# A change to a kernel

A Trainium2 kernel in raw Bass. Each change is traced through the code before it is run; then its result is given, and at the end why.

## The inputs

From the reference program:

~~~python
D_MODEL = 1024
BATCH = 1
SEQ = 1024
DEPTH = 1
DEC_BATCH = 8
DEC_SEQ = 16
PAST_LEN = 256
CHUNK = 64
HEAD_DIM = 64
D_MIX = D_MODEL
D_FOX = D_MIX // 4
H_FOX = D_FOX // HEAD_DIM
D_BAND = D_MIX // 4
H_BAND = D_BAND // HEAD_DIM
D_LRU = D_MIX // 2
LRU_BLOCKS = 8
LRU_BW = D_LRU // LRU_BLOCKS
LRU_CONV = 4
RGLRU_C = 8.0
BAND_PREV = 8
BAND_LEN = (BAND_PREV + 1) * CHUNK
BAND_KEEP = BAND_PREV * CHUNK
REL_CLIP = 128
N_REL = REL_CLIP + CHUNK
D_FF = 3 * D_MODEL
FFN_CONV = 3
FOX_QBLOCK = 128
RMS_EPS = 1e-6
NEG_INF = -1e30
ATTN_SCALE = HEAD_DIM ** -0.5
SPLIT_SIZES = (D_FOX, D_FOX, D_FOX, H_FOX, D_LRU, D_LRU, D_BAND, D_BAND, D_BAND)
N_IN = 3 * D_FOX + H_FOX + 2 * D_LRU + 3 * D_BAND
kernel_name = 'hybrid_streaming_encoder_step'
~~~

The reference program's inputs, by name, type and shape:

~~~text
x_prompt: float32 [1, 1024, 1024]
x_sample: float32 [8, 16, 1024]
cache_fox_k: float32 [1, 8, 256, 4, 64]
cache_fox_v: float32 [1, 8, 256, 4, 64]
cache_fox_logf: float32 [1, 8, 256, 4]
cache_band_k: float32 [1, 8, 256, 4, 64]
cache_band_v: float32 [1, 8, 256, 4, 64]
state_lru_h: float32 [1, 8, 512]
state_lru_conv: float32 [1, 8, 3, 512]
state_ffn_conv: float32 [1, 8, 2, 3072]
norm_g: float32 [1, 4, 1024]
w_in: float32 [1, 1024, 2564]
b_forget: float32 [1, 4]
lru_conv_w: float32 [1, 4, 512]
lru_conv_b: float32 [1, 512]
lru_wa: float32 [1, 8, 64, 64]
lru_ba: float32 [1, 512]
lru_wx: float32 [1, 8, 64, 64]
lru_bx: float32 [1, 512]
lru_lambda: float32 [1, 512]
rel_bias: float32 [1, 4, 192]
w_out: float32 [1, 1024, 1024]
w_up: float32 [1, 1024, 6144]
ffn_conv_w: float32 [1, 3, 3072]
ffn_conv_b: float32 [1, 3072]
w_down: float32 [1, 3072, 1024]
~~~

## The kernel

This version passes the check below. Parts that the changes do not touch are left out, as marked.

~~~python
import itertools
from contextlib import ExitStack
import concourse.bass as bass
from concourse import mybir
F32 = mybir.dt.float32
F32R = mybir.dt.float32r
BF16 = mybir.dt.bfloat16
ALU = mybir.AluOpType
ACT = mybir.ActivationFunctionType
AX = mybir.AxisListType
P = 128
D = 1024
KD = D // P
SEQ = 1024
NPT = SEQ // P
NS, TS = 8, 16
T = SEQ + NS * TS
NT = T // P
CW = T // 3
# ... lines 20 to 27 left out
FT = DFF // P
PW = CW
KH = KD // 2
NSTEPS_D = 3 * FT
NREL = 192
BANDW = 640
# ... lines 34 to 37 left out
SK = PAST + TS
# ... lines 39 to 41 left out
FH = FCONV - 1
FPAD = FH + SEQ + NS * (FH + TS)
FW = FPAD - FH
# ... lines 45 to 68 left out
    for j, after in enumerate(GATES_AFTER):
# ... lines 70 to 97 left out
STEPS = attention_steps()
# ... lines 99 to 111 left out
W_OUT_ORDER = (8, 4, 1, 2, 5, 0, 3, 6, 7)
# ... lines 113 to 151 left out
B_CHAIN, B_P2, B_P3, B_P5, B_CG, B_P4, B_CV = 0, 1, 2, 3, 4, 6, 7
GATE, S2, S1, S4, S3, VAL = range(1, 7)
# ... lines 154 to 160 left out
        self.eng, self.sem, self.base, self.n = eng, sem, 0, 0
# ... lines 162 to 165 left out
def encoder_step(nc, i, o):
    with ExitStack() as ctx:
        def sb(name, shape, dt=F32, stack=ctx):
            return stack.enter_context(nc.sbuf_tensor(name, shape, dt))
        def sem(name):
            return ctx.enter_context(nc.semaphore(name))
# ... lines 172 to 177 left out
        stat = sb("stat", [P, 320])
        logf = sb("logf", [P, NT, H])
        with ExitStack() as s:
            act_hi = sb("act_hi", [P, KD, T], F32R, s)
            act_lo = sb("act_lo", [P, KD, T], F32R, s)
# ... lines 183 to 199 left out
        with ExitStack() as s:
# ... lines 201 to 203 left out
        with ExitStack() as s:
            w_hi = sb("w_hi", [P, 3, 2048], F32R, s)
            w_lo = sb("w_lo", [P, 3, 2048], F32R, s)
        with ExitStack() as s:
            cache_k_low = sb("cache_k_low", [P, NS // 2, 2, DH], F32, s)
            cum_b = sb("cum_b", [P, H, SEQ], F32, s)
# ... lines 210 to 222 stand in the diff
        def raw_half(r):
            return raw_all[:, 1040 * (r % 2):1040 * (r % 2 + 1)] if r // 2 == FV else raw[:, r % 2, :]
        with ExitStack() as s:
            x_in = sb("x_in", [P, 3, D], F32, s)
            y_in = sb("y_in", [P, 2, D], F32, s)
# ... lines 228 to 239 stand in the diff
            xpad = sb("xpad", [P, LPAD], F32, s)
            xconv = sb("xconv", [P, LW], F32, s)
            gate_r = sb("gate_r", [P, LW], F32, s)
            gate_i = sb("gate_i", [P, LW], F32, s)
            stage = sb("stage", [P, 2, 3, DH], F32, s)
        with ExitStack() as s:
# ... lines 246 to 252 left out
        with ExitStack() as s:
            sb("probs_gap", [P, 2 * 2048], F32, s)
            early_hi = sb("early_hi", [P, KD, P], F32R, s)
            early_lo = sb("early_lo", [P, KD, P], F32R, s)
        with ExitStack() as s:
            wx_hi = sb("wx_hi", [P, 2048], F32R, s)
            wx_lo = sb("wx_lo", [P, 2048], F32R, s)
            y2 = sb("y2", [P, D], F32, s)
            x1 = sb("x1", [P, D], F32, s)
            x_res = sb("x_res", [P, D], F32, s)
# ... lines 263 to 268 stand in the diff
        cache_cum = probs_t[0:H * NS, 1, 0:PAST]
        new_cum = probs_t[0:H, 1, PAST:PAST + P]
        rel_rows = k_rows[:, 0:6, :].rearrange("p a b -> p (a b)").rearrange("p (h c) -> p h c", h=H)
        state_rows = probs_t[:, 1, 512:1024]
        PS = ctx.enter_context(nc.psum_tensor("PS", [P, 8, 512], F32))
# ... lines 274 to 277 left out
        f_dram = nc.dram_tensor("f_scratch", [DFF, T], F32, kind="Internal").ap()
# ... lines 279 to 304 left out
        EPSC = 32
        RMIN, RSUM, RINV = 34, 38, 42
        SS1, SS2, SS3 = 48, 57, 66
# ... lines 308 to 320 left out
        dve_step = sem("dve_step")
# ... lines 322 to 326 left out
        lo_ready = sem("lo_ready")
# ... lines 328 to 380 left out
        mixed = sem("mixed")
        mix_sq = sem("mix_sq")
        x1_ready = sem("x1_ready")
        x1_sq = sem("x1_sq")
        y2_ready = sem("y2_ready")
        y2_turned = sem("y2_turned")
        x1_stored = sem("x1_stored")
        h2_hi = sem("h2_hi")
        h2_lo = sem("h2_lo")
        t2_ready = sem("t2_ready")
        t4_ready = sem("t4_ready")
        t_hi_ready = sem("t_hi_ready")
        t_lo_ready = sem("t_lo_ready")
# ... lines 394 to 399 stand in the diff
        cg_done = sem("cg_done")
        p6_done = sem("p6_done")
        p5_done = sem("p5_done")
        p3_done = sem("p3_done")
        p4_done = sem("p4_done")
        p7_done = sem("p7_done")
        cv_done = sem("cv_done")
        p1_done = sem("p1_done")
        p1_copied = sem("p1_copied")
# ... lines 409 to 419 left out
        dw_loaded = [sem("dw_loaded0"), sem("dw_loaded1")]
        f_loaded = [sem("f_loaded0"), sem("f_loaded1")]
        dw_hi_ready = sem("dw_hi_ready")
        f_hi_ready = sem("f_hi_ready")
        down_lo_ready = sem("down_lo_ready")
        step_done = sem("step_done")
# ... lines 426 to 439 left out
        MIX_AHEAD = 3
# ... lines 441 to 448 left out
        def mixed_banks(t):
            if t == 0:
                return 0
            return 6 if t % 2 == 0 else 2
# ... lines 453 to 476 left out
        def keys_of(n):
            st = STEPS[n]
            if st[0] == "kt":
                return kt_s[:, 2 * st[1]:2 * st[1] + 2, :, :].rearrange("p b t c -> p (b t c)"), 1024
# ... lines 481 to 504 stand in the diff
            assert NO % 2 == 1 and STEPS[n] == ("kf", n)
            if n < 2:
                return PS[:, (6, 4)[n]:(8, 6)[n], :].rearrange("p b c -> p (b c)")
# ... lines 508 to 513 left out
        def _(sp):
# ... lines 515 to 519 left out
            sp.dma_start(gains[:, 0, :], i["norm_g"][0, 0:1, :].to_broadcast([P, D])).then_inc(gain_loaded, 16)
# ... lines 521 to 524 left out
            def load_in(r):
                c0 = UNITS[r // 2][1]
                k0 = 4 * (r % 2)
# ... lines 528 to 550 left out
            for q in range(8):
                r = R_OUT + q
                h, k0 = q // 4, 2 * (q % 4)
# ... lines 554 to 566 left out
            def load_up_val(j, c0):
                sp.dma_start(raw[:, 1, :].rearrange("p (k c) -> p k c", k=KD),
                             w_up[:, c0].rearrange("(k p) c -> p k c", p=P)).then_inc(up_val_loaded, 16)
# ... lines 570 to 573 left out
            for t in range(NT):
                if t == 0:
                    sp.wait_ge(att_out_used, outputs_until(LAST["sb"]))
                else:
                    sp.wait_ge(x1_ready, t)
                sp.dma_start(x_res[:, :], rows_of(xp, xs, W_OUT_ORDER[t])).then_inc(res_loaded, 16)
            sp.wait_ge(y2_ready, NT)
            sp.dma_start(gains[:, 0, :], i["norm_g"][0, 3:4, :].to_broadcast([P, D])).then_inc(gain3_loaded, 16)
            def load_next_up(j):
                sp.wait_ge(up_lo_ready, j * 6 + GATE)
                sp.wait_ge(sums_ready, j * 4 + 4)
                load_up_gate(j + 1, bass.ds(j * P + P, P))
                sp.wait_ge(up_lo_ready, j * 6 + VAL)
                load_up_val(j + 1, bass.ds(j * P + (DFF + P), P))
            def store_f(j):
                sp.wait_ge(f_ready, j + 1)
                sp.dma_start(f_dram[bass.ds(j * P, P), :], f_out[:, :]).then_inc(f_stored, 16)
# ... lines 591 to 595 left out
            def load_down(n):
                tiles, k = divmod(n, FT)
                if n == 0:
                    sp.wait_ge(up_lo_ready, (FT - 1) * 6 + GATE)
                    sp.wait_ge(sums_ready, 4 * FT)
                elif n == 1:
                    sp.wait_ge(up_lo_ready, (FT - 1) * 6 + VAL)
# ... lines 603 to 610 stand in the diff
                  .then_inc(f_loaded[n % 2], 16)
            def store_y(t):
# ... lines 613 to 615 left out
            for n in range(NSTEPS_D):
# ... lines 617 to 619 left out
                if n == X1_BACK_AT[0]:
                    sp.wait_ge(x1_stored, 16 * NT)
# ... lines 622 to 632 left out
        def _(pool):
# ... lines 634 to 654 left out
            for slot, row, src in loads:
                pool.dma_start(chan_rows[row:row + src.shape[0], slot, :], src).then_inc(chan_loaded, 16)
# ... lines 657 to 744 left out
            def fourth_operand(t, n):
                pool.wait_ge(t2_ready, n + 1)
                left = mix[:, KH:KD, t * P:(t + 1) * P]
                pool.tensor_tensor(left, mix[:, KH:KD, PW + t * P:PW + (t + 1) * P], left, ALU.subtract)\
                    .then_inc(t4_ready, 1)
            made = 0
            def store_x1(t):
                pool.wait_ge(x1_ready, t + 1)
                pool.dma_start(rows_of(yp, ys, W_OUT_ORDER[t]), x1[:, :]).then_inc(x1_stored, 16)
            for t in range(NT - 1):
                store_x1(t)
                if t >= 1 and is_second(t - 1):
# ... lines 757 to 763 stand in the diff
                pool.tensor_tensor(sum_of("s1"), w21, w22, ALU.add).then_inc(sums_ready, 1)
                pool.wait_ge(sums_ready, j * 4 + 1)
# ... lines 766 to 775 stand in the diff
            pool.wait_ge(ffn_rows_ready, 6)
            pool.dma_start(o["ffn_conv_p"].rearrange("l b k c -> (l b k) c"), ffn_rows[0:FH, :]).then_inc(stored, 16)
# ... lines 778 to 780 left out
        def _(act):
            step = Chain(act, act_step)
            def norm_hi(t):
                act.wait_ge(x_turned, t + 1)
                act.activation(act_hi[:, :, t * P:(t + 1) * P], turned_x(t), ACT.Copy).then_inc(hi_ready, 1)
            def split_hi(r, dst):
                act.wait_ge(raw_loaded[r % 2], 16 * (r // 2 + 1))
                act.activation(dst, raw_half(r), ACT.Copy).then_inc(w_hi_ready, 1)
# ... lines 789 to 802 left out
            for t in range(NT):
# ... lines 804 to 807 left out
                step(act.activation(square0[:, :], x_in[:, t % 3, :], ACT.Square,
                                    accum_out=stat[:, SS0 + t:SS0 + t + 1]))
                act.activation(stat[:, RM0 + t:RM0 + t + 1], stat[:, SS0 + t:SS0 + t + 1], ACT.Sqrt,
                               scale=1.0 / D, bias=stat[:, EPSC:EPSC + 1]).then_inc(rms_ready, 1)
# ... lines 812 to 829 left out
            for n, (kind, u, j) in enumerate(OUTS):
# ... lines 831 to 833 left out
                elif kind == "x":
                    act.wait_ge(out_done, n + 1)
                    act.activation(mix[:, MIX_OF_X[j], :].rearrange("p (b c) -> p b c", b=3), banks[:, :, 0:CW],
                                   ACT.Copy).then_inc(out_used, 1)
# ... lines 838 to 850 left out
                elif kind in ("gate_r", "gate_i"):
# ... lines 852 to 859 left out
                    act.activation((gate_r, gate_i)[g][:, :].rearrange("p (b c) -> p b c", b=3),
                                   banks[:, :, 0:LW // 3], ACT.Sigmoid, bias=lru_const(5 + g, j)).then_inc(out_used, 1)
                    if g:
# ... lines 863 to 868 left out
                        act.activation(xpad[:, 0:LW], xpad[:, 0:LW], ACT.Sqrt).then_inc(root_ready, 1)
# ... lines 870 to 879 left out
                elif kind in ("fq", "bq"):
                    act.wait_ge(conv_ready, LT)
                    act.wait_ge(out_done, n + 1)
                    act.activation(mix[:, (0 if kind == "fq" else 6) + j, :].rearrange("p (b c) -> p b c", b=3),
                                   banks[:, :, 0:CW], ACT.Copy, scale=QS).then_inc(out_used, 1)
                    if kind == "fq" and j == 0:
                        act.wait_ge(state_turned, 1)
                        act.activation(state_rows[0:36, :], PS[0:36, 7, :], ACT.Copy).then_inc(rows_ready, 1)
# ... lines 888 to 913 left out
            def exponent(n):
# ... lines 915 to 917 left out
                act.activation(p_r, p_r, ACT.Exp, scale=-1.0, bias=stat[:, RMIN + r % 4:RMIN + r % 4 + 1],
                               accum_out=stat[:, RSUM + r % 4:RSUM + r % 4 + 1]).then_inc(exp_ready, 1)
# ... lines 920 to 925 left out
            def mix_hi(i):
                source, hi, _ = mix_parts(i)
                act.activation(hi, source, ACT.Copy).then_inc(hi_ready, 1)
# ... lines 929 to 936 left out
            for m in range(NUNIT):
# ... lines 938 to 947 left out
                if m == EARLY_HI_AT:
                    act.wait_ge(att_out_used, outputs_until(LAST["sb"]))
                    mix_hi(0)
                if m in OUT_SPLITS:
                    out_split(OUT_SPLITS.index(m))
            act.wait_ge(scores_ready, NSTEP)
            act.wait_ge(att_out, NOUT - 2)
            mix_hi(1)
            act.wait_ge(att_out_used, NOUT)
            for t in range(2, MIX_AHEAD):
                mix_hi(t)
            def part_hi(source, dst):
# ... lines 960 to 966 stand in the diff
            def val_hi(j):
# ... lines 968 to 973 stand in the diff
                act.wait_ge(y2_turned, i + 1)
                t = W_OUT_ORDER[i]
                c0, k0 = t * P, KH if is_right(t) else 0
                turned = PS[:, 4:6, :].rearrange("p b (k c) -> p (b k) c", c=P)
                if t < 6 and not is_second(i):
                    act.activation(mix[:, :, c0:c0 + P], turned, ACT.Copy)
                elif is_left(t):
                    act.activation(mix[:, KH:KD, c0:c0 + P], turned[:, KH:KD, :], ACT.Copy)
# ... lines 982 to 1015 stand in the diff
                act.activation(gate_pad[:, FH + SEQ:].rearrange("p (b c) -> p b c", b=NS)[:, :, FH:],
                               PS[:, B_CG, SEQ - 2 * PW:PW].rearrange("p (b c) -> p b c", b=NS), ACT.Copy)\
                    .then_inc(gate_evac, 1)
            def copy_p1(j):
                act.wait_ge(p1_done, j + 1)
                act.activation(gate_pad[:, FH:FH + PW], PS[:, B_CHAIN, 0:PW], ACT.Copy).then_inc(p1_copied, 1)
            def copy_u2(j):
                act.wait_ge(p6_done, j + 1)
                act.activation(gate_pad[:, FH + PW:FH + 2 * PW], PS[:, B_CHAIN, 0:PW], ACT.Copy).then_inc(u2_copied, 1)
            def copy_u3(j):
                act.wait_ge(p7_done, j + 1)
                act.activation(val_sum[:, PW:2 * PW], PS[:, B_CHAIN, 0:PW], ACT.Copy).then_inc(u3_copied, 1)
            def up_tile(j, last):
# ... lines 1029 to 1031 left out
                copy_p1(j)
                gate_right(j)
                if not last:
                    gate_hi(j + 1)
                copy_u2(j)
                if not last:
                    sum_hi(j + 1, "s2", 2)
                    act.wait_ge(p5_done, j + 1)
# ... lines 1040 to 1045 stand in the diff
                if not last:
                    sum_hi(j + 1, "s3", 4)
# ... lines 1048 to 1066 stand in the diff
            sum_hi(1, "s2", 2)
            sum_hi(1, "s1", 1)
            sum_hi(1, "s4", 3)
            gelu(0)
            sum_hi(1, "s3", 4)
# ... lines 1072 to 1088 stand in the diff
                   .then_inc(ffn_rows_ready, 1)
            def square_out(t):
                tiles, i = divmod(t, 3)
                if i < 2:
                    act.wait_ge(down_done, 2 * tiles + i + 1)
                else:
                    act.wait_ge(step_done, FT * (tiles + 1))
                b0 = down_banks(t)
                step(act.activation(square3[:, :], PS[:, b0:b0 + 2, :].rearrange("p b c -> p (b c)"), ACT.Square,
# ... lines 1098 to 1104 stand in the diff
                down_hi(n)
                if n in STATE_ROWS_AT:
                    ffn_rows_out(STATE_ROWS_AT.index(n))
            def square_half(h):
# ... lines 1109 to 1111 left out
                return act.activation(square3[:, 0:512], PS[:, down_banks(NT - 1) + h, :], ACT.Square,
                                      accum_out=stat[:, SS3 + NT - 1:SS3 + NT])
# ... lines 1114 to 1117 left out
            act.activation(stat[:, SS3 + NT - 1:SS3 + NT], stat[:, SS3 + NT - 1:SS3 + NT], ACT.Sqrt, scale=1.0 / D,
                           bias=stat[:, SS3 + NT:SS3 + NT + 1]).then_inc(f_sq, 1)
        @block.vector
        def _(dve):
            step = Chain(dve, dve_step)
            def subtract(out, a, hi):
                return dve.tensor_tensor(out, a, hi.bitcast(F32), ALU.subtract)
# ... lines 1125 to 1136 left out
            def norm_lo(t):
                dve.wait_ge(hi_ready, t + 1)
                cols = slice(t * P, (t + 1) * P)
                subtract(act_lo[:, :, cols], turned_x(t), act_hi[:, :, cols]).then_inc(lo_ready, 1)
            def split_lo(r, hi, lo):
                dve.wait_ge(w_hi_ready, r + 1)
                subtract(lo, raw_half(r), hi).then_inc(w_lo_ready, 1)
            def split_unit_half(u, half):
                split_lo(2 * u + half, unit_half(w_hi_all, u, half), unit_half(w_lo_all, u, half))
            dve.memset(stat[:, EPSC:EPSC + 1], EPS).then_inc(eps_ready, 1)
# ... lines 1147 to 1168 left out
            def lru_conv(j):
                x = mix[:, MIX_OF_X[j], :]
                dve.wait_ge(out_used, OUTS.index(("x", 1 + j // 2, j)) + 1)
# ... lines 1172 to 1186 left out
            def lru_scan(j):
# ... lines 1188 to 1198 left out
                dve.wait_ge(out_used, OUTS.index(("y", 3 + j // 2, j)) + 1)
# ... lines 1200 to 1280 left out
            def take_scores(n):
# ... lines 1282 to 1295 left out
                if st[0] == "sf":
                    w, bias = SK, fox_bias_s[:, st[1], :]
                elif st[0] == "sb":
                    w, bias = SK, band_bias_s[:, :]
                elif st[0] == "pf":
                    w = P * key_blocks(st)[1]
                    bias = cum_b[:, st[1], 0:w]
                else:
                    w = P * key_blocks(st)[1]
                    bias = band_bias[:, st[1], BANDW - w:BANDW]
                if r >= 4:
                    dve.wait_ge(probs_turned, r - 3)
                dve.tensor_tensor_reduce(out=probs_of(r)[:, 0:w], in0=src[:, 0:w], in1=bias, scale=1.0, scalar=START,
                                         op0=ALU.add, op1=ALU.min,
                                         accum_out=stat[:, RMIN + r % 4:RMIN + r % 4 + 1]).then_inc(scores_used[s], 1)
# ... lines 1311 to 1339 left out
            def mix_lo(i):
                source, hi, lo = mix_parts(i)
                dve.wait_ge(hi_ready, NT + i + 1)
                subtract(lo, source, hi).then_inc(lo_ready, 1)
# ... lines 1344 to 1346 left out
            for m in range(NUNIT):
# ... lines 1348 to 1365 left out
                if m in OUT_SPLITS:
                    q = OUT_SPLITS.index(m)
# ... lines 1368 to 1372 left out
            mix_lo(1)
            take_output(NOUT - 1)
            for t in range(2, MIX_AHEAD):
# ... lines 1376 to 1382 stand in the diff
            def val_lo(j):
# ... lines 1384 to 1389 stand in the diff
            def h2_lo_half(i):
                t = W_OUT_ORDER[i]
                c0, k0 = t * P, KH if is_right(t) else 0
                turned = PS[:, 4:6, :].rearrange("p b (k c) -> p (b k) c", c=P)
                dve.wait_ge(h2_hi, i + 1)
                if is_second(i) and is_left(t):
                    left, right = mix[:, 0:KH, c0:c0 + P], mix[:, 0:KH, c0 + PW:c0 + PW + P]
                    low = mix[:, KH:KD, c0 + PW:c0 + PW + P]
                    step(dve.tensor_tensor(left, right, turned[:, 0:KH, :], ALU.subtract))
                    step(dve.tensor_tensor(right, low, right, ALU.subtract))
                    dve.tensor_tensor(low, low, left, ALU.subtract).then_inc(t2_ready, 1)
                ins = subtract(act_lo[:, k0:, c0:c0 + P], turned[:, k0:, :], act_hi[:, k0:, c0:c0 + P])
                if is_second(i) and is_right(t):
                    left = mix[:, 0:KH, c0 - PW:c0 - PW + P]
                    step(dve.tensor_tensor(left, turned[:, 0:KH, :], left, ALU.subtract))
                    dve.tensor_tensor(mix[:, KH:KD, c0:c0 + P], turned[:, KH:KD, :], left, ALU.subtract)\
                       .then_inc(t2_ready, 1)
                    right = mix[:, 0:KH, c0:c0 + P]
                    ins = dve.tensor_tensor(right, turned[:, KH:KD, :], right, ALU.subtract)
                ins.then_inc(h2_lo, 1)
            for t in range(NT):
                if t + MIX_AHEAD < NT:
# ... lines 1412 to 1417 stand in the diff
                step(dve.reciprocal(inv, inv))
                if t == 0:
# ... lines 1420 to 1436 stand in the diff
                out = gate_pad[:, FH:FH + PW]
                dve.tensor_tensor(out, out, PS[:, B_P2, 0:PW], ALU.add).then_inc(left_summed, 1)
            def right_sum(j):
                dve.wait_ge(u2_copied, j + 1)
                dve.wait_ge(p5_done, j + 1)
                out = gate_pad[:, FH + PW:FH + 2 * PW]
                dve.tensor_tensor(out, out, PS[:, B_P5, 0:PW], ALU.add).then_inc(right_summed, 1)
            def right_rest(j):
                dve.wait_ge(p3_done, j + 1)
                dve.wait_ge(right_summed, j + 1)
                out = gate_pad[:, FH + PW:FH + 2 * PW]
                dve.tensor_tensor(out, out, PS[:, B_P3, 0:PW], ALU.add).then_inc(gate_summed, 1)
            def val_sums(j):
# ... lines 1450 to 1452 left out
                dve.tensor_tensor(out, out, PS[:, B_P5, 0:PW], ALU.add).then_inc(val_taken, 1)
            fpitch = FH + TS
            pads = gate_pad[:, FH + SEQ:FPAD].rearrange("p (b c) -> p b c", b=NS)
            def convolve(j):
# ... lines 1457 to 1465 left out
                dve.scalar_tensor_tensor(gate_conv[:, :], gate_pad[:, 2:2 + FW], ffn_const[:, bass.ds(j + 2 * FT, 1)],
                                         gate_conv[:, :], ALU.mult, ALU.add).then_inc(fconv_ready, 1)
# ... lines 1468 to 1482 left out
            def up_tile(j, last):
# ... lines 1484 to 1489 left out
                if not last:
                    gate_lo(j + 1)
                    sum_lo(j + 1, "s2", S2)
                right_sum(j)
                if not last:
# ... lines 1495 to 1516 stand in the diff
            val_sums(0)
            convolve(0)
            gate_lo(1)
            sum_lo(1, "s2", S2)
            sum_lo(1, "s1", S1)
            sum_lo(1, "s4", S4)
            sum_lo(1, "s3", S3)
# ... lines 1524 to 1526 left out
            with dve.Fori(2, FT - 1) as j:
                step.base, step.n = j * steps_of_tile + (before - 2 * steps_of_tile), 0
                up_tile(j, False)
# ... lines 1530 to 1540 stand in the diff
                step(dve.reciprocal(inv, inv))
                if t == 0:
                    dve.wait_ge(gain3_loaded, 16)
# ... lines 1544 to 1554 left out
            for n in range(NSTEPS_D):
                if n == 2:
                    dve.wait_ge(f_stored, 16 * (FT - 1))
                    make_f(FT - 1)
# ... lines 1559 to 1565 stand in the diff
                    dve.tensor_scalar(stat[:, SS3 + NT:SS3 + NT + 1], stat[:, SS3 + NT - 1:SS3 + NT], 1.0 / D, EPS,
                                      ALU.mult, ALU.add).then_inc(half_bias, 1)
                finish(t)
        @block.tensor
        def _(pe):
# ... lines 1571 to 1573 left out
            acts = (act_hi, act_lo)
# ... lines 1575 to 1584 left out
            def turn_x(t):
                pe.wait_ge(y_ready, t + 1)
                if t >= 2:
                    pe.wait_ge(lo_ready, t - 1)
# ... lines 1589 to 1591 left out
            def fk_tile(t):
                pe.wait_ge(w_lo_ready, 2)
                pe.wait_ge(lo_ready, t + 1)
# ... lines 1595 to 1615 left out
            pe.wait_ge(lo_ready, 1)
# ... lines 1617 to 1628 left out
            pe.wait_ge(lo_ready, NT)
# ... lines 1630 to 1720 left out
            def prompt_scores(m):
# ... lines 1722 to 1724 left out
                k0, nk = key_blocks(STEPS[2 * m])
# ... lines 1726 to 1784 left out
            def values(v):
# ... lines 1786 to 1799 left out
                if st[0][0] == "p":
                    vals = v_f if st[0] == "pf" else v_b
                    k0, nk = key_blocks(st)
# ... lines 1803 to 1833 left out
            def early_product(n):
                for piece in range(early_done[0], early_done[0] + n):
                    h, k0, m = 1 - piece // 6, 4 * (piece // 3 % 2), piece % 3
# ... lines 1837 to 1847 left out
                    if piece == 11:
                        last.then_inc(mixed, 1)
# ... lines 1850 to 1867 left out
            def turn_y2(t):
                pe.wait_ge(y2_ready, t + 1)
                if t >= 1:
                    pe.wait_ge(h2_lo, t)
# ... lines 1872 to 1875 left out
            for t in range(1, NT):
                c0 = W_OUT_ORDER[t] * P
                pe.wait_ge(lo_ready, NT + t + 1)
                if t >= 2:
                    pe.wait_ge(x1_ready, t - 1)
# ... lines 1881 to 1886 left out
                last.then_inc(mixed, 1)
                turn_y2(t - 1)
            def product(bank, weight, moving, start=True, stop=True):
                for m, (wp, xp) in enumerate(((0, 0), (0, 1), (1, 0))):
                    for k in range(KH):
                        last = pe.matmul(PS[:, bank, 0:PW], up_weight(weight, wp)[:, k, :], moving(xp)[:, k, :],
                                         start=start and m == 0 and k == 0, stop=stop and m == 2 and k == KH - 1,
                                         skip_group_check=bank == B_CHAIN)
                return last
            def h2_block(k0, c0):
                return lambda part: acts[part][:, k0:k0 + KH, c0:c0 + PW]
            def t_block(name):
                return lambda part: t_part(name, part)
            def left_products(j, first):
                pe.wait_ge(up_lo_ready, j * 6 + GATE)
                product(B_CHAIN, "w11", h2_block(0, 0)).then_inc(p1_done, 1)
                if not first:
                    pe.wait_ge(val_taken, j)
                product(B_P2, "w12", h2_block(KH, 0)).then_inc(p2_done, 1)
            def cg_product():
                product(B_CG, "w11", h2_block(0, 2 * PW), stop=False)
                product(B_CG, "w12", h2_block(KH, 2 * PW), start=False).then_inc(cg_done, 1)
            def p6_product(j):
                pe.wait_ge(p1_copied, j + 1)
                pe.wait_ge(up_lo_ready, j * 6 + S2)
                product(B_CHAIN, "s2", t_block("t2"), start=False).then_inc(p6_done, 1)
            def p5_product(j):
                pe.wait_ge(up_lo_ready, j * 6 + S1)
                product(B_P5, "s1", t_block("t1")).then_inc(p5_done, 1)
            def p3_product(j):
                pe.wait_ge(up_lo_ready, j * 6 + S4)
                product(B_P3, "s4", h2_block(KH, PW)).then_inc(p3_done, 1)
            def p4_product(j):
                pe.wait_ge(up_lo_ready, j * 6 + VAL)
                product(B_P4, "w22", t_block("t4")).then_inc(p4_done, 1)
            def p7_product(j):
                pe.wait_ge(u2_copied, j + 1)
                product(B_CHAIN, "s3", t_block("t3"), start=False).then_inc(p7_done, 1)
            def cv_product():
                product(B_CV, "w21", h2_block(0, 2 * PW), stop=False)
                product(B_CV, "w22", h2_block(KH, 2 * PW), start=False).then_inc(cv_done, 1)
            def up_tile(j):
# ... lines 1929 to 1934 left out
                p3_product(j)
                p4_product(j)
                p7_product(j)
                pe.wait_ge(f_ready, j)
# ... lines 1939 to 1957 stand in the diff
            with pe.Fori(1, FT) as j:
                up_tile(j)
            def turn_states(c):
# ... lines 1961 to 1964 left out
                for k in range(4):
                    last = turn(PS[0:18, 6 + c % 2, k * P:(k + 1) * P], ffn_state[:, 4 * c + k, :])
                last.then_inc(ffn_turned, 1)
            def down_step(n):
                tiles, k = divmod(n, FT)
                pe.wait_ge(down_lo_ready, 2 * n + 2)
# ... lines 1971 to 1983 left out
                last.then_inc(step_done, 1)
            def last_steps():
                pe.wait_ge(down_lo_ready, 2 * NSTEPS_D)
# ... lines 1987 to 2035 left out
~~~

## The check

Each version is built for the chip and then run in the instruction-level simulator with its race detector on. The run must end, and the outputs must be finite and agree with the reference within bounds. A version can fail by a data race, a semaphore race, a deadlock, NaN or inf, wrong values, a read of memory that it has not written, or a refusal by the build. The simulator fills memory that was never written with NaN and refuses most reads of bytes that still belong to an earlier tile.

## Change 1, to the kernel above

~~~diff
--- before.py
+++ after.py
@@ -210,13 +210,16 @@
             kt_s = sb("kt_s", [P, NS, 2, PAST], F32, s)
             cache_k_high = sb("cache_k_high", [P, NS // 2, 2, DH], F32, s)
         with ExitStack() as s:
-            t_split = sb("t_split", [P, 4, 2, KH, PW], F32R, s)
+            t34_hi = sb("t34_hi", [P, 2, KH, PW], F32R, s)
+            gate_pad = sb("gate_pad", [P, FPAD], F32, s)
+            gate_conv = sb("gate_conv", [P, FW], F32, s)
+            val_sum = sb("val_sum", [P, 2 * PW], F32, s)
+            f_out = sb("f_out", [P, T], F32, s)
+            ffn_state = sb("ffn_state", [P, FT, 18], F32, s)
+            f_raw = sb("f_raw", [P, 2, PW], F32, s)
+            f_split = sb("f_split", [P, 4, 2, PW], F32R, s)
         with ExitStack() as s:
-            dw_1 = sb("dw_1", [P, 1, 2, D], F32R, s)
-            f_raw = sb("f_raw", [P, 2, PW], F32, s)
-            sb("f_gap", [P, 256], F32, s)
-            f_split = sb("f_split", [P, 4, 2, PW], F32R, s)
-            dw_23 = sb("dw_23", [P, 2, 2, D], F32R, s)
+            dw_2 = sb("dw_2", [P, 2, D], F32R, s)
         sb("region_w", [P, 2 * 3 * 2048 + 224])
         raw_all = sb("raw", [P, 2 * 1040])
         raw = raw_all[:, 16:16 + 2048].rearrange("p (s c) -> p s c", s=2)
@@ -228,12 +231,9 @@
             square0 = sb("square0", [P, D], F32, s)
             chan_rows = sb("chan_rows", [P, 6, P], F32, s)
         with ExitStack() as s:
-            gate_pad = sb("gate_pad", [P, FPAD], F32, s)
-            gate_conv = sb("gate_conv", [P, FW], F32, s)
-            val_sum = sb("val_sum", [P, 2 * PW], F32, s)
-            f_out = sb("f_out", [P, T], F32, s)
-            ffn_state = sb("ffn_state", [P, FT, 18], F32, s)
-            dw_0 = sb("dw_0", [P, 1, 2, D], F32R, s)
+            mix_r = sb("mix_r", [P, KD, T], F32R, s)
+        with ExitStack() as s:
+            dw_3 = sb("dw_3", [P, 2, D], F32R, s)
         mix = sb("mix", [P, KD, T])
         with ExitStack() as s:
             gate_w = sb("gate_w", [P, 2, LT, P], F32, s)
@@ -263,6 +263,9 @@
         with ExitStack() as s:
             up_sum = sb("up_sum", [P, 4, KH * P], F32, s)
             up_split = sb("up_split", [P, 5, 2, KH * P], F32R, s)
+        with ExitStack() as s:
+            dw_0 = sb("dw_0", [P, 2, D], F32R, s)
+            dw_1 = sb("dw_1", [P, 2, D], F32R, s)
         cum_rows = probs[0:H, 0, 0:SEQ]
         one_rows = probs[0:H * NS, 1, 0:SEQ]
         restart_rows = probs[0:H, 1, PAST:PAST + P]
@@ -394,6 +397,8 @@
         up_gate_loaded = sem("up_gate_loaded")
         up_val_loaded = sem("up_val_loaded")
         sums_ready = sem("sums_ready")
+        w22_hi_ready = sem("w22_hi_ready")
+        w22_lo_ready = sem("w22_lo_ready")
         up_hi_ready = sem("up_hi_ready")
         up_lo_ready = sem("up_lo_ready")
         p2_done = sem("p2_done")
@@ -481,24 +486,30 @@
             cols, w = (slice(0, SEQ), SEQ) if st[1] < 2 else (slice(SEQ, T), P)
             return (kt_f if st[0] == "kf" else kt_b)[:, st[1] % 2, cols], w
         def up_weight(name, part):
-            if name in ("w11", "w12", "w21"):
-                c0 = PW + P * ("w11", "w12", "w21").index(name)
-                return (act_hi, act_lo)[part][:, 0:KH, c0:c0 + P]
-            return up_split[:, ("s2", "s1", "s4", "s3", "w22").index(name), part, :].rearrange("p (k c) -> p k c", k=KH)
+            if name in ("w11", "w12"):
+                k0, c0 = KH * ("w11", "w12").index(name), 2 * PW + P * part
+                return mix_r[:, k0:k0 + KH, c0:c0 + P]
+            if name == "s2":
+                return mix_r[:, KH * part:KH * (part + 1), 2 * PW + 2 * P:T]
+            return up_split[:, ("s1", "s4", "w21", "s3", "w22").index(name), part, :].rearrange("p (k c) -> p k c", k=KH)
         def gate_weights(part):
-            return (act_hi, act_lo)[part][:, 0:KH, PW:PW + 2 * P].rearrange("p k (s c) -> p s k c", s=2)
+            return mix_r[:, :, 2 * PW + P * part:2 * PW + P * (part + 1)]
         raw_gate = raw[:, 0, :].rearrange("p (s k c) -> p s k c", s=2, k=KH)
+        raw_gate_rows = raw[:, 0, :].rearrange("p (k c) -> p k c", k=KD)
         raw_val = raw[:, 1, :].rearrange("p (s k c) -> p s k c", s=2, k=KH)
         def sum_of(name):
             return up_sum[:, ("s1", "s2", "s4", "s3").index(name), :].rearrange("p (k c) -> p k c", k=KH)
-        def t_source(name):
+        def t_source(name, buffer=mix):
             k0, c0 = {"t1": (0, 0), "t4": (KH, 0), "t3": (0, PW), "t2": (KH, PW)}[name]
-            return mix[:, k0:k0 + KH, c0:c0 + PW]
+            return buffer[:, k0:k0 + KH, c0:c0 + PW]
         def t_part(name, part):
-            return t_split[:, ("t2", "t1", "t4", "t3").index(name), part, :, :]
+            if part == 1:
+                return t_source(name, mix_r)
+            if name in ("t1", "t2"):
+                return (act_hi, act_lo)[("t1", "t2").index(name)][:, 0:KH, PW:2 * PW]
+            return t34_hi[:, ("t3", "t4").index(name), :, :]
         def down_weight(n, part):
-            slot = n % 4
-            return (dw_0[:, 0], dw_1[:, 0], dw_23[:, 0], dw_23[:, 1])[slot][:, part, :]
+            return (dw_0, dw_1, dw_2, dw_3)[n % 4][:, part, :]
         def last_columns(t):
             return [slice(0, D)] if t < NT - 1 else [slice(0, 512), slice(512, D)]
         def first_keys(n):
@@ -603,8 +614,6 @@
                 else:
                     sp.wait_ge(down_lo_ready, 2 * (n - 1))
                 sp.dma_start(raw[:, n % 2, :], w_down[k * P:(k + 1) * P, :]).then_inc(dw_loaded[n % 2], 16)
-                if n == 0:
-                    sp.wait_ge(p6_done, FT)
                 if n < FT:
                     sp.wait_ge(f_stored, 16 * (k + 1))
                 sp.dma_start(f_raw[:, n % 2, :], f_dram[k * P:(k + 1) * P, tiles * PW:(tiles + 1) * PW])\
@@ -757,7 +766,7 @@
                     fourth_operand(W_OUT_ORDER[t - 1] % 3, made)
                     made += 1
             assert made == 3
-            def weight_sums(j):
+            def weight_sums(j, between=None):
                 w11, w12, w21, w22 = raw_gate[:, 0], raw_gate[:, 1], raw_val[:, 0], raw_val[:, 1]
                 pool.wait_ge(up_gate_loaded, j * 16 + 16)
                 pool.wait_ge(up_val_loaded, j * 16 + 16)
@@ -766,10 +775,11 @@
                 pool.tensor_tensor(sum_of("s2"), sum_of("s1"), w11, ALU.subtract).then_inc(sums_ready, 1)
                 pool.wait_ge(sums_ready, j * 4 + 2)
                 pool.tensor_tensor(sum_of("s4"), w12, sum_of("s2"), ALU.subtract).then_inc(sums_ready, 1)
+                if between:
+                    between()
                 pool.tensor_tensor(sum_of("s3"), w11, w21, ALU.subtract).then_inc(sums_ready, 1)
             pool.wait_ge(mixed, NT)
-            weight_sums(0)
-            store_x1(NT - 1)
+            weight_sums(0, lambda: store_x1(NT - 1))
             with pool.Fori(1, FT) as j:
                 pool.wait_ge(up_lo_ready, j * 6 + (S3 - 6))
                 weight_sums(j)
@@ -960,7 +970,7 @@
                 return act.activation(dst, source, ACT.Copy)
             def gate_hi(j):
                 act.wait_ge(up_gate_loaded, j * 16 + 16)
-                part_hi(raw_gate, gate_weights(0)).then_inc(up_hi_ready, 1)
+                part_hi(raw_gate_rows, gate_weights(0)).then_inc(up_hi_ready, 1)
             def sum_hi(j, name, made):
                 act.wait_ge(sums_ready, j * 4 + made)
                 part_hi(sum_of(name), up_weight(name, 0)).then_inc(up_hi_ready, 1)
@@ -968,6 +978,11 @@
                 act.wait_ge(up_val_loaded, j * 16 + 16)
                 part_hi(raw_val[:, 0], up_weight("w21", 0))
                 part_hi(raw_val[:, 1], up_weight("w22", 0)).then_inc(up_hi_ready, 1)
+            def w22_hi():
+                act.wait_ge(up_val_loaded, 16)
+                part_hi(raw_val[:, 1], up_weight("w22", 0)).then_inc(w22_hi_ready, 1)
+            def w21_hi():
+                part_hi(raw_val[:, 0], up_weight("w21", 0)).then_inc(up_hi_ready, 1)
             def t_operand_hi(name):
                 part_hi(t_source(name), t_part(name, 0)).then_inc(t_hi_ready, 1)
             def h2_half(i):
@@ -982,34 +997,19 @@
                 elif is_right(t):
                     act.activation(mix[:, 0:KH, c0:c0 + P], turned[:, 0:KH, :], ACT.Copy)
                 act.activation(act_hi[:, k0:, c0:c0 + P], turned[:, k0:, :], ACT.Copy).then_inc(h2_hi, 1)
-            for t in range(NT):
-                s0 = mixed_banks(t)
-                if t + MIX_AHEAD < NT:
-                    mix_hi(t + MIX_AHEAD)
-                if t == NT - 1:
-                    act.wait_ge(mixed, max(W_OUT_ORDER.index(q) for q in (3, 4)) + 1)
-                    gate_hi(0)
-                if t >= 1:
-                    act.wait_ge(x1_stored, 16 * t)
-                    act.wait_ge(y2_ready, t)
-                act.wait_ge(mixed, t + 1)
-                step(act.activation(x1[:, :], PS[:, s0:s0 + 2, :].rearrange("p b c -> p (b c)"), ACT.Square,
-                                    accum_out=stat[:, SS1 + t:SS1 + t + 1]))
-                act.activation(stat[:, SS1 + t:SS1 + t + 1], stat[:, SS1 + t:SS1 + t + 1], ACT.Sqrt, scale=1.0 / D,
-                               bias=stat[:, EPSC:EPSC + 1]).then_inc(mix_sq, 1)
-                if t >= 1:
-                    h2_half(t - 1)
-                if t == NT - 1:
-                    act.wait_ge(t2_ready, 3)
-                    act.wait_ge(mixed, NT)
-                    t_operand_hi("t1")
-                act.wait_ge(x1_ready, t + 1)
-                step(act.activation(y2[:, :], x1[:, :], ACT.Square, accum_out=stat[:, SS2 + t:SS2 + t + 1]))
-                act.activation(stat[:, SS2 + t:SS2 + t + 1], stat[:, SS2 + t:SS2 + t + 1], ACT.Sqrt, scale=1.0 / D,
-                               bias=stat[:, EPSC:EPSC + 1]).then_inc(x1_sq, 1)
-            act.wait_ge(h2_lo, max(W_OUT_ORDER.index(q) for q in (3, 4, 5)) + 1)
-            t_operand_hi("t3")
-            sum_hi(0, "s1", 1)
+            def down_hi(n):
+                if n >= 4:
+                    act.wait_ge(step_done, n - 3)
+                elif n == 0:
+                    act.wait_ge(up_lo_ready, (FT - 1) * 6 + S3)
+                elif n == 1:
+                    act.wait_ge(p3_done, FT)
+                elif n == 2:
+                    act.wait_ge(p7_done, FT)
+                act.wait_ge(dw_loaded[n % 2], 16 * (n // 2 + 1))
+                act.activation(down_weight(n, 0), raw[:, n % 2, :], ACT.Copy).then_inc(dw_hi_ready, 1)
+                act.wait_ge(f_loaded[n % 2], 16 * (n // 2 + 1))
+                act.activation(f_split[:, n % 4, 0, :], f_raw[:, n % 2, :], ACT.Copy).then_inc(f_hi_ready, 1)
             def gate_right(j):
                 act.wait_ge(cg_done, j + 1)
                 act.activation(gate_pad[:, FH + 2 * PW:FH + SEQ], PS[:, B_CG, 0:SEQ - 2 * PW], ACT.Copy)
@@ -1040,6 +1040,8 @@
                     sum_hi(j + 1, "s1", 1)
                     act.wait_ge(p3_done, j + 1)
                     sum_hi(j + 1, "s4", 3)
+                else:
+                    down_hi(0)
                 act.wait_ge(f_ready, j)
                 copy_u3(j)
                 gelu(j)
@@ -1048,19 +1050,48 @@
             def gelu(j):
                 act.wait_ge(fconv_ready, j + 1)
                 act.activation(gate_conv[:, :], gate_conv[:, :], ACT.Gelu_apprx_tanh).then_inc(gelu_ready, 1)
-            t_operand_hi("t2")
-            sum_hi(0, "s2", 2)
-            act.wait_ge(t_lo_ready, 2)
-            copy_p1(0)
-            h2_half(NT - 1)
-            act.wait_ge(t_lo_ready, 3)
-            copy_u2(0)
+            for t in range(NT):
+                s0 = mixed_banks(t)
+                if t + MIX_AHEAD < NT:
+                    mix_hi(t + MIX_AHEAD)
+                if t == NT - 1:
+                    act.wait_ge(lo_ready, 2 * NT)
+                    gate_hi(0)
+                    act.wait_ge(mixed, max(W_OUT_ORDER.index(q) for q in (3, 4, 5)) + 1)
+                    act.wait_ge(t2_ready, 3)
+                    t_operand_hi("t1")
+                    t_operand_hi("t2")
+                if t >= 1:
+                    act.wait_ge(x1_stored, 16 * t)
+                    act.wait_ge(y2_ready, t)
+                act.wait_ge(mixed, t + 1)
+                step(act.activation(x1[:, :], PS[:, s0:s0 + 2, :].rearrange("p b c -> p (b c)"), ACT.Square,
+                                    accum_out=stat[:, SS1 + t:SS1 + t + 1]))
+                act.activation(stat[:, SS1 + t:SS1 + t + 1], stat[:, SS1 + t:SS1 + t + 1], ACT.Sqrt, scale=1.0 / D,
+                               bias=stat[:, EPSC:EPSC + 1]).then_inc(mix_sq, 1)
+                if t == NT - 1:
+                    sum_hi(0, "s1", 1)
+                if t >= 1:
+                    h2_half(t - 1)
+                if t == NT - 1:
+                    copy_p1(0)
+                    sum_hi(0, "s2", 2)
+                    sum_hi(0, "s4", 3)
+                act.wait_ge(x1_ready, t + 1)
+                step(act.activation(y2[:, :], x1[:, :], ACT.Square, accum_out=stat[:, SS2 + t:SS2 + t + 1]))
+                act.activation(stat[:, SS2 + t:SS2 + t + 1], stat[:, SS2 + t:SS2 + t + 1], ACT.Sqrt, scale=1.0 / D,
+                               bias=stat[:, EPSC:EPSC + 1]).then_inc(x1_sq, 1)
             act.wait_ge(t4_ready, 3)
             t_operand_hi("t4")
-            sum_hi(0, "s4", 3)
+            w22_hi()
+            copy_u2(0)
+            act.wait_ge(h2_lo, max(W_OUT_ORDER.index(q) for q in (3, 4, 5)) + 1)
+            t_operand_hi("t3")
             act.wait_ge(x1_stored, 16 * NT)
+            act.wait_ge(y2_ready, NT)
             sum_hi(0, "s3", 4)
-            val_hi(0)
+            h2_half(NT - 1)
+            w21_hi()
             copy_u3(0)
             gate_right(0)
             gate_hi(1)
@@ -1072,17 +1103,6 @@
             with act.Fori(1, FT - 1) as j:
                 up_tile(j, False)
             up_tile(FT - 1, True)
-            def down_hi(n):
-                if n >= 4:
-                    act.wait_ge(step_done, n - 3)
-                elif n == 0:
-                    act.wait_ge(p5_done, FT)
-                elif n >= 2:
-                    act.wait_ge(p7_done, FT)
-                act.wait_ge(dw_loaded[n % 2], 16 * (n // 2 + 1))
-                act.activation(down_weight(n, 0), raw[:, n % 2, :], ACT.Copy).then_inc(dw_hi_ready, 1)
-                act.wait_ge(f_loaded[n % 2], 16 * (n // 2 + 1))
-                act.activation(f_split[:, n % 4, 0, :], f_raw[:, n % 2, :], ACT.Copy).then_inc(f_hi_ready, 1)
             def ffn_rows_out(c):
                 act.wait_ge(ffn_turned, c + 1)
                 act.activation(ffn_rows[0:18, c * 512:(c + 1) * 512], PS[0:18, 6 + c % 2, :], ACT.Copy)\
@@ -1098,7 +1118,7 @@
                                     accum_out=stat[:, SS3 + t:SS3 + t + 1]))
                 act.activation(stat[:, SS3 + t:SS3 + t + 1], stat[:, SS3 + t:SS3 + t + 1], ACT.Sqrt, scale=1.0 / D,
                                bias=stat[:, EPSC:EPSC + 1]).then_inc(f_sq, 1)
-            for n in range(NSTEPS_D):
+            for n in range(1, NSTEPS_D):
                 if n in (FT + 3, 2 * FT + 3):
                     for t in range(3 * (n // FT - 1), 3 * (n // FT)):
                         square_out(t)
@@ -1376,7 +1396,7 @@
                 mix_lo(t)
             def gate_lo(j):
                 dve.wait_ge(up_hi_ready, j * 6 + GATE)
-                subtract(gate_weights(1), raw_gate, gate_weights(0)).then_inc(up_lo_ready, 1)
+                subtract(gate_weights(1), raw_gate_rows, gate_weights(0)).then_inc(up_lo_ready, 1)
             def sum_lo(j, name, count):
                 dve.wait_ge(up_hi_ready, j * 6 + count)
                 subtract(up_weight(name, 1), sum_of(name), up_weight(name, 0)).then_inc(up_lo_ready, 1)
@@ -1384,6 +1404,12 @@
                 dve.wait_ge(up_hi_ready, j * 6 + VAL)
                 subtract(up_weight("w21", 1), raw_val[:, 0], up_weight("w21", 0))
                 subtract(up_weight("w22", 1), raw_val[:, 1], up_weight("w22", 0)).then_inc(up_lo_ready, 1)
+            def w22_lo():
+                dve.wait_ge(w22_hi_ready, 1)
+                subtract(up_weight("w22", 1), raw_val[:, 1], up_weight("w22", 0)).then_inc(w22_lo_ready, 1)
+            def w21_lo():
+                dve.wait_ge(up_hi_ready, VAL)
+                subtract(up_weight("w21", 1), raw_val[:, 0], up_weight("w21", 0)).then_inc(up_lo_ready, 1)
             def t_operand_lo(name, count):
                 dve.wait_ge(t_hi_ready, count)
                 subtract(t_part(name, 1), t_source(name), t_part(name, 0)).then_inc(t_lo_ready, 1)
@@ -1412,6 +1438,9 @@
                     mix_lo(t + MIX_AHEAD)
                 if t == NT - 1:
                     gate_lo(0)
+                    t_operand_lo("t1", 1)
+                    dve.wait_ge(t4_ready, 3)
+                    t_operand_lo("t2", 2)
                 s0 = mixed_banks(t)
                 dve.wait_ge(mix_sq, t + 1)
                 inv = stat[:, SS1 + t:SS1 + t + 1]
@@ -1420,17 +1449,25 @@
                     dve.wait_ge(gain2_loaded, 32)
                 step(dve.scalar_tensor_tensor(x1[:, :], PS[:, s0:s0 + 2, :].rearrange("p b c -> p (b c)"), inv,
                                               gains[:, 0, :], ALU.mult, ALU.mult))
+                if t == NT - 1:
+                    sum_lo(0, "s1", 2)
                 dve.wait_ge(res_loaded, 16 * (t + 1))
                 dve.tensor_tensor(x1[:, :], x1[:, :], x_res[:, :], ALU.add).then_inc(x1_ready, 1)
-                if t >= 1:
+                if t == NT - 1:
+                    sum_lo(0, "s2", 3)
+                    sum_lo(0, "s4", 4)
+                elif t >= 1:
                     h2_lo_half(t - 1)
-                if t == NT - 1:
-                    t_operand_lo("t1", 1)
                 dve.wait_ge(x1_sq, t + 1)
                 inv = stat[:, SS2 + t:SS2 + t + 1]
                 step(dve.reciprocal(inv, inv))
                 dve.scalar_tensor_tensor(y2[:, :], x1[:, :], inv, gains[:, 1, :], ALU.mult, ALU.mult)\
                    .then_inc(y2_ready, 1)
+            def down_lo(n):
+                dve.wait_ge(dw_hi_ready, n + 1)
+                subtract(down_weight(n, 1), raw[:, n % 2, :], down_weight(n, 0)).then_inc(down_lo_ready, 1)
+                dve.wait_ge(f_hi_ready, n + 1)
+                subtract(f_split[:, n % 4, 1, :], f_raw[:, n % 2, :], f_split[:, n % 4, 0, :]).then_inc(down_lo_ready, 1)
             def left_sum(j):
                 dve.wait_ge(p1_copied, j + 1)
                 dve.wait_ge(p2_done, j + 1)
@@ -1495,22 +1532,22 @@
                     sum_lo(j + 1, "s1", S1)
                 right_rest(j)
                 convolve(j)
-                if not last:
+                if last:
+                    down_lo(0)
+                else:
                     sum_lo(j + 1, "s4", S4)
                 val_sums(j)
                 if not last:
                     sum_lo(j + 1, "s3", S3)
-            t_operand_lo("t3", 2)
-            sum_lo(0, "s1", S2)
+            t_operand_lo("t4", 3)
+            w22_lo()
+            h2_lo_half(NT - 2)
             dve.memset(gate_pad[:, 0:FH], 0.0)
             left_sum(0)
-            t_operand_lo("t2", 3)
-            sum_lo(0, "s2", S1)
+            sum_lo(0, "s3", 5)
+            t_operand_lo("t3", 4)
             h2_lo_half(NT - 1)
-            t_operand_lo("t4", 4)
-            sum_lo(0, "s4", S4)
-            sum_lo(0, "s3", S3)
-            val_lo(0)
+            w21_lo()
             history(0)
             right_sum(0)
             right_rest(0)
@@ -1530,11 +1567,6 @@
                 assert step.n == steps_of_tile
             step.base, step.n = 0, before + (FT - 3) * steps_of_tile
             up_tile(FT - 1, True)
-            def down_lo(n):
-                dve.wait_ge(dw_hi_ready, n + 1)
-                subtract(down_weight(n, 1), raw[:, n % 2, :], down_weight(n, 0)).then_inc(down_lo_ready, 1)
-                dve.wait_ge(f_hi_ready, n + 1)
-                subtract(f_split[:, n % 4, 1, :], f_raw[:, n % 2, :], f_split[:, n % 4, 0, :]).then_inc(down_lo_ready, 1)
             def finish(t):
                 dve.wait_ge(f_sq, t + 1)
                 inv, b0 = stat[:, SS3 + t:SS3 + t + 1], down_banks(t)
@@ -1559,7 +1591,8 @@
                 if n in (FT + 3, 2 * FT + 3):
                     for t in range(3 * (n // FT - 1), 3 * (n // FT)):
                         finish(t)
-                down_lo(n)
+                if n:
+                    down_lo(n)
             for t in range(6, NT):
                 if t == NT - 1:
                     dve.wait_ge(half_sq, 1)
@@ -1939,19 +1972,23 @@
                 cv_product()
             pe.wait_ge(h2_lo, NT - 2)
             left_products(0, True)
-            pe.wait_ge(x1_ready, NT)
+            pe.wait_ge(x1_ready, NT - 1)
+            pe.wait_ge(t_lo_ready, 1)
+            pe.wait_ge(up_lo_ready, 2)
+            product(B_P5, "s1", t_block("t1")).then_inc(p5_done, 1)
             pe.wait_ge(t_lo_ready, 2)
-            pe.wait_ge(up_lo_ready, S2)
-            product(B_P5, "s1", t_block("t1")).then_inc(p5_done, 1)
+            pe.wait_ge(p1_copied, 1)
+            pe.wait_ge(up_lo_ready, 3)
+            product(B_CHAIN, "s2", t_block("t2"), start=False).then_inc(p6_done, 1)
+            p3_product(0)
             turn_y2(NT - 1)
             pe.wait_ge(t_lo_ready, 3)
-            pe.wait_ge(p1_copied, 1)
-            pe.wait_ge(up_lo_ready, S1)
-            product(B_CHAIN, "s2", t_block("t2"), start=False).then_inc(p6_done, 1)
-            p3_product(0)
+            pe.wait_ge(w22_lo_ready, 1)
+            product(B_P4, "w22", t_block("t4")).then_inc(p4_done, 1)
             pe.wait_ge(t_lo_ready, 4)
-            p4_product(0)
+            pe.wait_ge(up_lo_ready, S3)
             p7_product(0)
+            pe.wait_ge(up_lo_ready, VAL)
             pe.wait_ge(h2_lo, NT)
             cg_product()
             cv_product()
~~~

### Trace

1. The hunks in order.
 - Region W: `t_split` gives way to `t34_hi`, `gate_pad`, `gate_conv`, `val_sum`, `f_out`, `ffn_state`, `f_raw` and `f_split`; `dw_2` overlays `t34_hi`.
 - Mix region: `mix_r` and `dw_3` overlay `mix`.
 - Last region: `dw_0` and `dw_1` overlay `up_sum` and `up_split`.
 - Two semaphores are added: `w22_hi_ready`, `w22_lo_ready`.
 - `up_weight`, `gate_weights`, `t_part` and `down_weight` are remapped.
 - SP loses `wait_ge(p6_done, FT)`; Pool puts `store_x1(NT - 1)` before s3.
 - ACT, DVE and PE have their first-tile sequences reordered; step 0 of the down phase moves into the last up tile.

2. Space. The new W scope holds 12288 + 4680 + 4672 + 3072 + 4608 + 1728 + 3072 + 12288 = 46408 bytes (FPAD = 2 + 1024 + 144 = 1170; 24 feature tiles assumed). `region_w` reserves 12512 floats = 50048 bytes. `dw_2` and `dw_3` are 8192 bytes each and lie inside their regions.

3. Layout of the last region: `wx_hi` 0–8191, `wx_lo` 8192–16383, `y2` 16384, `x1` 20480, `x_res` 24576. `up_sum` covers 0–8191. `up_split` slots follow at 4096 bytes each: s1 and s4 on `wx_lo`, w21 on `y2`, s3 on `x1`, w22 on `x_res`. `dw_0` is exactly `up_sum`; `dw_1` is slots s1 and s4.

4. Are those tenants dead?
 - s1, s4 and the sums: Pool does `pool.wait_ge(mixed, NT)` first, and ACT waits for sums.
 - w22 follows ACT's `wait_ge(x1_ready, t + 1)` at t = 8, after DVE's last read of `x_res`.
 - s3 follows `x1_stored, 16 * NT` and the new `y2_ready, NT`, covering both the DMA read and the DVE read of `x1`.
 - w21 follows `h2_half(NT - 1)`, whose `y2_turned` wait covers PE's read of `y2`.

5. Gate weights in `mix_r` columns 768–1023 and s2 in 1024–1151 sit on tiles 6 to 8. Could `mix_lo` still be reading them? ACT's new `wait_ge(lo_ready, 2 * NT)` covers all nine, and ACT issued every `mix_hi` by t = 5. `h2_half` writes `mix` only for tiles below 6. Shapes agree: `raw_gate_rows` is [P, 8, 128], w11 rows 0–3 and w12 rows 4–7.

6. Hi parts of t1 and t2 go to rows 0–3, columns 384–767 of `act_hi` and `act_lo`. W_out products for tiles 3, 4 and 5 read those at order indices 6, 1 and 4; ACT waits `mixed` >= 7. Right tiles' h2 uses k0 = KH, so rows 0–3 are not rewritten.

7. Low parts overwrite `mix` in place. t1: DVE waits `t_hi` 1; Pool's `fourth_operand` does not read rows 0–3. t2: Pool reads it, and `dve.wait_ge(t4_ready, 3)` precedes the subtract. t4 hi waits `t4_ready` 3. t3 hi waits `h2_lo` 7, past index 6, the last right-hand update. Output and input coincide element for element.

8. First-tile counts. ACT's `up_hi_ready`: gate 1, s1 2, s2 3, s4 4, s3 5, w21 6. DVE waits 1, 2, 3, 4, 5, VAL = 6 and signals in the same order. PE asks 1, 2 for s1, 3 for s2, S4 = 4, S3 = 5, VAL = 6. w22 has its own pair. The t order is t1, t2, t4, t3 on both engines, matching PE's 1, 2, 3, 4. Pool's j = 1 wait is `up_lo_ready` 5, reached after all four sums.

9. Does the reordering deadlock? `t2_ready` 3 comes from `h2_lo_half(6)` in DVE's t = 7. `t4_ready` 3 comes in Pool's t = 7, needing `x1_ready` 8. `left_products(0)` needs `h2_lo` 7, given by the same DVE call, and gate low. ACT's `copy_p1(0)` precedes its `x1_ready` 9 wait, but p1 does not need that value. DVE's last x1 needs s1 hi, issued by ACT before `copy_p1`, and Pool's first sum, which precedes `between`. Pool's store then waits `x1_ready` 9, and s2 and s4 were summed before it.

10. Continuing: PE does p6 after s2 low, then p3. `turn_y2(8)` needs `y2_ready` 9 and `h2_lo` 8; DVE gives the latter after t4 low and `w22_lo`, both fed by ACT before `copy_u2(0)`. Then ACT does t3, s3, `h2_half(8)` and w21; DVE does s3, t3, h2 and w21. PE's p4, p7, cg and cv follow. No cycle appears.

11. PSUM. p5 and p3 write banks 3 and 2, used by mixed t = 7; `x1_ready` >= 8 means DVE has read them, after ACT's square. p4 writes bank 6 of mixed t = 8, after `turn_y2(8)` passed `y2_ready` 9. cg uses bank 4 after `h2_lo` 9. p6 adds to bank 0 after `p1_copied`.

12. `gate_pad` now lies on W_out weights. `copy_p1(0)` follows ACT's `mixed` 9 wait; the DVE memset follows `mix_sq` 9, signalled after that wait. t34 hi writes come later still.

13. Reuse of weights in the loop: `gate_right(j)` waits `cg_done` before `gate_hi(j + 1)`; `copy_u2` waits `p6_done` before s2; `p5_done` and `p3_done` precede s1 and s4; `copy_u3` precedes s3. The start of ACT's `up_tile`, where w21 is presumably split, is left out.

14. Down phase. `down_hi(0)` writes `up_sum` after `up_lo_ready` (FT-1)*6+S3, so DVE has finished reading. `dw_1` waits `p3_done` FT, with `copy_u3` passed as well. `dw_2` waits `p7_done` FT, covering t3 and the earlier p4; PE matmuls complete in order per the Trainium skill's TensorE page. `dw_3` covers rows 0 and 1 of `mix` (t1 and t3 low, w11, s2), all consumed before `cg_done`, `p6_done` and `p7_done`, which ACT has waited for. The dropped `p6_done` wait guarded `f_raw` over `t_split`; `f_raw` now shares with nothing live.

15. Could `down_hi(0)` inside the last up tile hang? It needs SP's loads 0. DVE calls `make_f(FT - 1)` only at n = 2, after `down_lo(1)`, so SP's first loads cannot follow that last store. `make_f(FT - 2)` must precede `convolve(FT - 1)`, since it reads `gate_conv`, and that stands before `down_lo(0)`. DVE's convolve needs `copy_u2`, which ACT does before `down_hi(0)`; ACT's gelu then needs only the convolve. SP's exact order is left out, but either placement completes.

16. Raw buffers: SP reloads the value half at `up_lo_ready` VAL, after `w21_lo`. `w22_lo` precedes it on DVE, whose queue the skill's PSUM page calls strict FIFO.

17. Weighing. Every aliasing found has a closing wait, and counts and orders match. The riskiest new access is w21 and s3 landing on `y2` and `x1`, closed by `h2_half(NT - 1)` and `act.wait_ge(y2_ready, NT)`. The remaining doubt lies in left-out lines. The forecast is a pass.

Verdict before the run: it passes the check (chance of passing: 83 in 100).

### Result

The version passed the check. It also gave the right result on a Trainium2 chip.

## Why change 1 passed

A near version failed with a data race:

~~~text
RaceCondition: Single-core race (core 0)
WRITE(up_split) without proper synchronization with prior op READ(x1) which is DVE instruction #636, but this WRITE is only synchronized with DVE instructions through #633.
[cut]
~~~

From that version to this one:

~~~diff
--- before.py
+++ after.py
@@ -1089,4 +1089,5 @@
             t_operand_hi("t3")
             act.wait_ge(x1_stored, 16 * NT)
+            act.wait_ge(y2_ready, NT)
             sum_hi(0, "s3", 4)
             h2_half(NT - 1)
~~~

The easiest place to break is the s3 slot of `up_split`. `up_sum` takes 8192 bytes and each slot 4096, so s3 starts at 20480, exactly on `x1`. ACT's `sum_hi(0, "s3", 4)` must therefore follow every reader of `x1`. `act.wait_ge(x1_stored, 16 * NT)` covers the stores, but not DVE's last read of `x1`. DVE still reads `x1` in `dve.scalar_tensor_tensor(y2[:, :], x1[:, :], inv, ...)`, which signals `y2_ready`; the added `act.wait_ge(y2_ready, NT)` closes that read.

The near version lacks only this line, and its message is WRITE(up_split) against READ(x1) by DVE #636, ordered only through #633. Likely #636 is the last y2 operation and #633 the s2 low subtract, which ACT knows through `copy_u2` and `p6_done`. With one id per compute operation, s4 low and the reciprocal lie between.

In the old order several waits before `sum_hi(0, "s3", 4)` covered that read, among them the `y2_turned` wait of `h2_half(NT - 1)` and `act.wait_ge(t_lo_ready, 2)`. The change moves `h2_half(NT - 1)` after it and drops the `t_lo_ready` waits. The rule comes from code and message: a write to reused bytes needs a wait that covers each other engine's last read.

The trace in hindsight. The forecast was right. Step 4 decided it: s3 follows `x1_stored, 16 * NT` and `y2_ready, NT`, "covering both the DMA read and the DVE read of `x1`"; step 17 names it again.

Step 14 is false in a detail: "`dw_3` covers rows 0 and 1 of `mix`". A row is 4608 bytes, so 8192 bytes reach only column 895 of row 1. Its conclusion stands. The other sums and counts recount correctly.

Step 12's "W_out weights", step 13's loop start and step 15's "either placement completes" rest on left-out lines. The pass settles step 15's hang doubt and shows no race in the simulator for the others.

To carry over. When a reorder moves a write into reused bytes ahead of the wait that used to cover it, list every reader of the old tile: a store's completion semaphore does not cover another engine's later read of the same tile.
